# Two transformer layers mixing attention, convolution, retention and latent attention

A Trainium2 kernel in Tile, and a series of changes to it. Each change is traced through the code, then its result is given.

The kernel runs two layers over 512 tokens of 1024 channels, taking weight slabs through `ring` in the fixed sequence of `ORDER`. Operands are kept as high and low `F32R` parts, and `mm3` accumulates three products of them into PSUM tiles handed out by `pt` and `pp`. Attention and retention heads are Python generators whose stages `pipeline` interleaves, and after each step it calls a `between` function that places gate tiles, group norms and copies into `hh` and `hl`. ScalarE and VectorE take results out of PSUM, while GPSIMD does powers, masks and some products. The semaphores follow from the order in which the code touches each tile, and the buffer count of a tag bounds how many of its tiles are live.

## The inputs

The reference program's inputs, by name, type and shape:

~~~text
x: float32 [1, 512, 1024]
c: float32 [1, 1024]
ada_w: float32 [1, 1024, 6144]
ada_b: float32 [1, 6144]
pre_mix_g: float32 [1, 1024]
post_mix_g: float32 [1, 1024]
pre_ffn_g: float32 [1, 1024]
post_ffn_g: float32 [1, 1024]
w_in: float32 [1, 1024, 4608]
conv_w: float32 [1, 31, 512]
conv_b: float32 [1, 512]
conv_ln_g: float32 [1, 512]
conv_ln_b: float32 [1, 512]
w_conv_out: float32 [1, 512, 1024]
w_att_out: float32 [1, 512, 1024]
w_o: float32 [1, 1024, 1024]
w_ffn_in: float32 [1, 1024, 5632]
w_ffn_out: float32 [1, 2816, 1024]
positions_2: int32 [1, 512]
attn_norm_w_2: float32 [1, 1024]
w_in_2: float32 [1, 1024, 2464]
ret_gn_w_2: float32 [1, 512]
mla_q_norm_w_2: float32 [1, 256]
w_uq_2: float32 [1, 256, 768]
mla_kv_norm_w_2: float32 [1, 128]
w_ukv_2: float32 [1, 128, 1024]
w_out_2: float32 [1, 1024, 1024]
ffn_norm_w_2: float32 [1, 1024]
w_up_2: float32 [1, 1024, 5632]
conv_w_2: float32 [1, 3, 5632]
conv_b_2: float32 [1, 5632]
w_down_2: float32 [1, 2816, 1024]
final_norm_w_2: float32 [1024]
~~~

## The kernel

This version passes the check below. Parts that the changes do not touch are left out, as marked.

~~~python
from contextlib import ExitStack
import numpy as np
import concourse.bass as bass
import concourse.tile as tile
from concourse import mybir
F32 = mybir.dt.float32
F32R = mybir.dt.float32r
BF16 = mybir.dt.bfloat16
I32 = mybir.dt.int32
AF = mybir.ActivationFunctionType
ALU = mybir.AluOpType
AX = mybir.AxisListType
PSUM = bass.MemoryType.PSUM
D = 1024
S = 512
KB = 8
NT = 4
NH = 8
DFF = 2816
NF = DFF // 128
TAPS = 31
EPS = 1e-6
NEG = -1e30
PI = float(np.float32(np.pi))
TWO_PI = 2.0 * np.pi
INV_FREQ = [float.fromhex(t) for t in """
# ... lines 27 to 35 left out
VEC = (
# ... lines 37 to 41 left out
VOFF = {}
NVEC = 0
# ... lines 44 to 46 left out
ROWS = ("post_mix_g", "ga1", "post_ffn_g", "ga2", "final_norm_w_2")
C_ID, C_STRICT, C_CAUSAL, C_KDEC, C_QDEC, C_FREQ = 0, 128, 256, 384, 416, 448
NCONST = 480
ORDER = (
# ... lines 51 to 54 left out
STICK_FILL = (
# ... lines 56 to 58 left out
WIN_OF = {"q": 8, "k": 12}
ORDER += [("win", 8), ("win", 12)]
for _f in STICK_FILL:
    ORDER += [(n, m) if n == "gate" else ("win", WIN_OF[n] + m) for n, m in _f]
for _p in range(4):
    ORDER += [("gate", 2 * _p), ("gate", 2 * _p + 1), ("cout", _p), ("aout", _p)]
ORDER += [("wo", k) for k in range(8)]
for _m in range(NF):
    ORDER += [("fin", _m), ("fin", NF + _m)]
ORDER += [("fout", k) for k in range(NF)]
ORDER += [("c2", i) for i in range(4)]
for _g in (1, 0, 2):
    ORDER += [("win2", 4 * _g + i) for i in range(4)]
ORDER += [("rg", 0), ("rg", 1), ("uq", 0), ("uq", 1), ("ukv", 0), ("rg", 2), ("rg", 3)]
ORDER += [("wo2", k) for k in range(8)]
for _m in range(NF):
    ORDER += [("up", _m), ("up", NF + _m)]
ORDER += [("down", k) for k in range(NF)]
AOFF = (0, 512, 896, 1152)
AGRP = ((0,), (1,), (2, 3))
NST = 2
def build(tc, nc, a, stop=None):
    stacks = []
    def pool(name, bufs=1, side="left", **kw):
        s = ExitStack()
        p = s.enter_context(tc.tile_pool(name=name, bufs=bufs, side=side, reuse_waits="tile", **kw))
        stacks.append(s)
        return p, s
    def close(*ss):
        for s in ss:
            s.close()
    def finish():
        for s in reversed(stacks):
            s.close()
    def dumpit(name, ap):
        if name in a:
            nc.sync.dma_start(out=a[name], in_=ap)
# ... lines 96 to 101 left out
    def pt():
        ps_t = psT.tile([128, 512], F32, tag="t", name="ps_t")
        return ps_t
    def pp():
        ps_p = psP.tile([128, 512], F32, tag="p", name="ps_p")
        return ps_p
    vec = const.tile([128, NVEC], F32)
    cst = const.tile([128, NCONST], F32)
    identb = const.tile([128, 128], BF16)
    strictb = const.tile([128, 128], BF16)
    causalb = const.tile([128, 128], BF16)
    ones = const.tile([128, 128], F32)
    mhalf = const.tile([128, 8], F32)
    eps1k = const.tile([128, 1], F32)
    zero = const.tile([128, 1], F32)
    halfpi = const.tile([128, 1], F32)
    cact = const.tile([128, 8], F32)
    adab1 = const.tile([128, 48], F32)
    modA = const.tile([128, 2, 8], F32)
    modB = const.tile([128, 2, 8], F32)
    an32 = const.tile([128, 16], F32)
    lat = const.tile([128, 3], F32)
    cos2 = const.tile([128, NT, 64], F32)
    sin2 = const.tile([128, NT, 64], F32)
    cosp = const.tile([128, NT, 32], F32)
    sinp = const.tile([128, NT, 32], F32)
    hh = hpool.tile([128, KB, S], F32R)
    hl = hpool.tile([128, KB, S], F32R)
    ident = cst[:, C_ID:C_ID + 128]
    def vcol(name, i):
        o = VOFF[name] + i
        return vec[:, o:o + 1]
# ... lines 134 to 139 left out
    def emit_slab():
# ... lines 141 to 144 left out
        w_st = ring.tile([128, 1024], F32, tag="st", bufs=NST, name="w_st")
        w_hi = ring.tile([128, 1024], F32R, tag="hi", bufs=4, name="w_hi")
        w_lo = ring.tile([128, 1024], F32R, tag="lo", bufs=4, name="w_lo")
# ... lines 148 to 152 left out
    def prefetch(n):
        while W.nxt < min(len(ORDER), W.got + n):
            emit_slab()
    def slab(key, ahead=2):
        assert ORDER[W.got] == key, (ORDER[W.got], key)
        W.got += 1
        if W.nxt < W.got:
            emit_slab()
        prefetch(ahead)
        return W.ready.pop(key)
    def mm3(out, lh, ll, rh, rl, start, stop):
        nc.tensor.matmul(out=out, lhsT=lh, rhs=rh, start=start, stop=False)
        nc.tensor.matmul(out=out, lhsT=lh, rhs=rl, start=False, stop=False)
        nc.tensor.matmul(out=out, lhsT=ll, rhs=rh, start=False, stop=stop)
    def lo_of(out, src, hi, eng=None):
        (eng or nc.vector).tensor_tensor(out=out, in0=src, in1=hi.bitcast(F32), op=ALU.subtract)
    def mtile(ps, w, rh, rl, nk, width, c0=0, t0=0, t1=S):
        wh, wl = w
        for k in range(nk):
            c = k * width + c0
            mm3(
                ps[:, t0:t1], wh[:, c:c + 128], wl[:, c:c + 128],
                rh[:, k, t0:t1], rl[:, k, t0:t1], k == 0, k == nk - 1,
            )
    def transposes(ps, srcs):
        for j, s in enumerate(srcs):
            r = s.shape[1]
            nc.tensor.transpose(out=ps[:r, j * 128:(j + 1) * 128], in_=s, identity=ident)
    def rstd(ss0, ss1, n_eps):
        q = sm.tile([128, 1], F32, tag="q", name="q")
        if ss1 is None:
            nc.vector.tensor_tensor(out=q, in0=ss0, in1=n_eps, op=ALU.add)
        else:
            nc.vector.scalar_tensor_tensor(
                out=q, in0=ss0, scalar=ss1, in1=n_eps, op0=ALU.add, op1=ALU.add
            )
        r = sm.tile([128, 1], F32, tag="r", name="r")
        nc.gpsimd.tensor_tensor(out=r, in0=q, in1=mhalf[:, 0:1], op=ALU.pow)
        return r
    def sumsq(src, jp):
        ss = sm.tile([128, 1], F32, tag="ss", name="ss")
        junk = jp.tile([128, 1024], BF16, tag="junk", name="junk", bufs=1)
        n = src.shape[1]
        nc.scalar.activation(out=junk[:, :n], in_=src, func=AF.Square, accum_out=ss)
        return ss
    def norm_of(x_t, jp, xn):
        r = rstd(sumsq(x_t, jp), None, eps1k)
        nc.vector.tensor_scalar(out=xn, in0=x_t, scalar1=r, scalar2=None, op0=ALU.mult)
    def evac_h(ps, kb, t0, n, sc, bi, ep):
# ... lines 202 to 208 left out
        else:
            nc.scalar.activation(out=dh, in_=ps, func=AF.Identity, scale=sc, bias=bi)
            hf = ep.tile([128, 512], F32, tag="hf", name="hf", bufs=2)
# ... lines 212 to 214 left out
            lo_of(dl, hf[:, :n], dh, nc.gpsimd)
    def to_h(xns, t0, scale, bias, ep):
        n = len(xns) * 128
        for kb in range(KB):
            ps = pt()
            transposes(ps, [xn[:, kb * 128:(kb + 1) * 128] for xn in xns])
            evac_h(ps[:, :n], kb, t0, n, scale(kb), bias(kb) if bias else None, ep)
    def gemm_tok(keys, operand, ncols, resident, seg=1):
        halves = (ncols + 511) // 512
        w = ncols // halves
        banks = {}
        for tt in range(NT):
            for hf in range(halves):
                banks[tt, hf] = (pt if tt == 0 and halves == 2 else pp)()
        nk = len(keys)
        ws = {}
        def run(ks, tts, hfs=range(halves)):
            for kk in ks:
                wh, wl = ws[kk]
                for j in range(seg):
                    rh, rl = operand(kk * seg + j)
                    for tt in tts:
                        hs = slice(tt * 128, tt * 128 + 128)
                        for hf in hfs:
                            c = j * ncols + hf * w
                            mm3(
                                banks[tt, hf][:, :w], rh[:, hs], rl[:, hs], wh[:, c:c + w], wl[:, c:c + w],
                                kk == 0 and j == 0, kk == nk - 1 and j == seg - 1,
                            )
        for kk in range(nk - resident):
            ws[kk] = slab(keys[kk])
            run([kk], range(NT))
        tail = range(nk - resident, nk)
        for kk in tail:
            ws[kk] = slab(keys[kk], 2 if kk < nk - 1 else 0)
        for tt in range(NT):
            for hf in range(halves):
                run(tail, (tt,), (hf,))
            if tt == NT - 1:
                prefetch(2)
            yield tt, banks
    def h_operand(k):
        return hh[:, k, :], hl[:, k, :]
    def update(banks, tt, x_in, x_out, grow, bp):
# ... lines 259 to 264 left out
        for hf in range(2):
            cs = slice(512 * hf, 512 * hf + 512)
            y = bp.tile([128, 512], F32, tag="y", name="y", bufs=2)
# ... lines 268 to 273 left out
    def boundary(gen, x_in, x_out, grow, scale, bias, bp, after=None):
        xns = []
        for tt, banks in gen:
            xi, xo = x_in(tt), x_out(tt)
            update(banks, tt, xi, xo, grow, bp)
            if after:
                after(tt, xo)
            xn = bp.tile([128, D], F32, tag="xn", name="xn", bufs=3)
            norm_of(xo, bp, xn)
            xns.append(xn)
            if tt % 2:
                to_h(xns, 128 * tt - 128, scale, bias, bp)
                xns = []
    class ADA:
        pool, tag, bufs = ring, "st", NST
    def ada_acc(chunk, ap_):
        accs = []
        for hf in range(2):
            ad = ADA.pool.tile([128, 4, 256], F32, tag=ADA.tag, bufs=ADA.bufs, name="ad")
            nc.sync.dma_start(out=ad, in_=a["ada"][chunk][:, 4 * hf:4 * hf + 4, :])
            accs.append((ad, ap_.tile([128, 256], F32, tag=f"acc{hf}", name="acc", bufs=1)))
# ... lines 295 to 306 left out
    def ada_cols(i, kb, g_name, ap_):
        acc = ada_acc(8 * i + kb, ap_)
        ps = pt()
        for s in range(2):
            nc.tensor.matmul(
                out=ps[:, s:s + 1], lhsT=acc[:, s * 128:(s + 1) * 128], rhs=ones[:, 0:1], start=True, stop=True
            )
        sh, sc = 24 * i + kb, 24 * i + 8 + kb
        nc.vector.tensor_tensor(
            out=modB[:, i, kb:kb + 1], in0=ps[:, 0:1], in1=vcol("ada_b", sh), op=ALU.add
        )
        nc.vector.scalar_tensor_tensor(
            out=modA[:, i, kb:kb + 1], in0=ps[:, 1:2], scalar=adab1[:, sc:sc + 1], in1=vcol(g_name, kb),
            op0=ALU.add, op1=ALU.mult,
        )
    def ga_row(i, grow, ap_, q, gp=None):
        cs = slice(q * 256, (q + 1) * 256)
        gr = (gp or ap_).tile([128, 2, 256], F32, tag="gr", name="gr", bufs=1)
# ... lines 325 to 342 left out
    cacc = endp.tile([128, 4, S], F32)
    of = endp.tile([128, 4, S], F32)
    gat = endp.tile([128, 8, S], F32)
# ... lines 346 to 348 left out
    xs = xin.tile([128, NT, D], F32)
    pos = xin.tile([128, NT], I32)
# ... lines 351 to 378 left out
    def rotary():
        posf = xin.tile([128, NT], F32)
        ang = xin.tile([128, NT, 32], F32)
        rn = xin.tile([128, NT, 32], F32)
# ... lines 383 to 433 left out
    v1 = vpool.tile([128, NT, NH, 128], F32R)
    cpool, c_s = pool("cpool")
    upad = cpool.tile([128, 4, TAPS - 1 + S], F32)
# ... lines 437 to 440 left out
    def glu_evac(m, val, gate):
        sg = etmp.tile([128, S], F32, tag="sg", name="sg")
        nc.scalar.activation(out=sg, in_=gate, func=AF.Sigmoid)
        nc.vector.tensor_tensor(out=upad[:, m, TAPS - 1:], in0=sg, in1=val, op=ALU.mult)
    def conv_all():
# ... lines 446 to 460 left out
        for tt in range(NT):
            ps = pt()
            transposes(ps, [cacc[:, m, tt * 128:(tt + 1) * 128] for m in range(4)])
            st = sm.tile([128, 6], F32, tag="bst", name="st")
            mv = sm.tile([128, 2], F32, tag="bmv", name="mv")
            nc.vector.bn_stats(out=st, in_=ps)
            nc.vector.bn_aggr(out=mv, in_=st)
            q = sm.tile([128, 1], F32, tag="q", name="q")
            nc.vector.tensor_scalar(out=q, in0=mv[:, 1:2], scalar1=EPS, scalar2=None, op0=ALU.add)
            r = sm.tile([128, 1], F32, tag="r", name="r")
# ... lines 471 to 475 left out
        for m in range(4):
            ps = pt()
            transposes(ps, [upad[:, tt, TAPS - 1 + m * 128:TAPS - 1 + (m + 1) * 128] for tt in range(NT)])
            s = etmp.tile([128, S], F32, tag="sg", name="s")
# ... lines 480 to 495 left out
    conv = conv_all()
    def step(g, n=1):
        for _ in range(n):
            next(g, None)
    def evac_v(ps, vt):
        src = (ps if len(ps.shape) == 3 else ps.rearrange("p (h e) -> p h e", e=64))
        nc.scalar.copy(vt[:, :, 0:64], src)
        lo_of(vt[:, :, 64:128], src, vt[:, :, 0:64])
# ... lines 504 to 507 left out
    def halves_of(b):
        return slice(64 * b, 64 * b + 64), slice(64 - 64 * b, 128 - 64 * b)
    def evac_stat(ps, p):
        t = []
        for b in range(2):
            st = p.tile([128, S], F32R, tag=f"st{b}", name=f"st{b}")
            o, z = halves_of(b)
            nc.scalar.copy(st[o], ps[o])
            lo_of(st[z], ps[o], st[o])
            t.append(st)
        return t
    def evac_mov(ps, p):
        t = []
        ml = p.tile([128, S], F32R, tag="ml", name="ml")
        for b in range(2):
            mt = p.tile([128, S], F32R, tag=f"mv{b}", name=f"mv{b}")
            o, z = halves_of(b)
            nc.scalar.copy(mt[o], ps[o])
            nc.scalar.copy(mt[z], ps[o])
            lo_of(ml[o], ps[o], mt[o])
            t.append(mt)
        return t, ml
    def a_tiles(p):
        ah, al = {}, {}
        for g, n in enumerate((512, 384, 384)):
            ah[g] = p.tile([128, n], F32R, tag=f"ah{g}", name="ah", bufs=2)
            al[g] = p.tile([128, n], F32R, tag=f"al{g}", name="al", bufs=2)
        return ah, al
    def a_slice(at, kb, c0, n):
        g = min(kb, 2)
        c = (256 if kb == 3 else 0) + c0
        return at[g][:, c:c + n]
    def a_transposes(blocks, p):
        ah, al = a_tiles(p)
        for g, grp in enumerate(AGRP):
            ps = pt()
            srcs = [blocks[i][:, kb * 128:(kb + 1) * 128] for kb in grp for i in range(kb, NT)]
            transposes(ps, srcs)
            n = 128 * len(srcs)
            nc.scalar.copy(ah[g][:, :n], ps[:, :n])
            lo_of(al[g][:, :n], ps[:, :n], ah[g][:, :n])
        return ah, al
    def av(vt, h, at, bank=pt):
        ps = bank()
        for kb in range(NT):
            n = S - kb * 128
            for j in range(2):
                nc.tensor.matmul(
                    out=ps[:, kb * 128:S], lhsT=vt(kb, h), rhs=a_slice(at[j], kb, 0, n),
                    start=(kb == 0 and j == 0), stop=(kb == NT - 1 and j == 1),
                )
        return ps
    def combine(ps, h, dst, p):
        o, z = halves_of(h % 2)
        part = p.tile([128, S], F32, tag="part", name="part", bufs=1)
        nc.scalar.copy(part[o], ps[z])
        nc.vector.tensor_tensor(out=dst[o], in0=ps[o], in1=part[o], op=ALU.add)
    def stick_head(h):
        p, b = divmod(h, 2)
        o, _ = halves_of(b)
        qs, ks, kl = qk[p]
        blocks = []
        for i in range(NT):
            n = (i + 1) * 128
            qb = slice(i * 128, n)
            z = pp()
            nc.tensor.matmul(out=z[:, :n], lhsT=qs[b][:, qb], rhs=ks[b][:, :n], start=True, stop=False)
            nc.tensor.matmul(out=z[:, :n], lhsT=qs[b][o, qb], rhs=kl[o, :n], start=False, stop=False)
            nc.tensor.matmul(out=z[:, qb], lhsT=identb, rhs=strictb, start=False, stop=True)
            sp = apool.tile([128, n], F32, tag=f"sp{i}", name="sp")
            kp = apool.tile([128, S], F32, tag="kp", name="kp")
            nc.scalar.activation(out=kp[:, :n], in_=z[:, :n], func=AF.Sigmoid, scale=-0.125)
            nc.scalar.activation(out=sp, in_=z[:, :n], func=AF.Sigmoid, scale=0.125)
            nc.vector.tensor_tensor_scan(
                out=kp[:, :n][:, ::-1], data0=kp[:, :n][:, ::-1], data1=zero.broadcast_to([128, n]),
                initial=1.0, op0=ALU.mult, op1=ALU.add,
            )
            (nc.gpsimd if h < 6 else nc.vector).tensor_tensor(
                out=sp[:, 0:n - 1], in0=sp[:, 0:n - 1], in1=kp[:, 1:n], op=ALU.mult
            )
            blocks.append(sp)
        yield
        at = a_transposes(blocks, apool)
        yield
        combine(av(lambda kb, h: v1[:, kb, h, :], h, at), h, of[:, p, :], apool)
        yield
    def pipeline(heads, stages, between):
        n = len(heads)
        for t in range(n + stages - 1):
            for h in range(max(0, t - stages + 1), min(n, t + 1)):
                next(heads[h])
            between(t)
    def gate_tile(m):
        g = pp()
        mtile(g, slab(("gate", m)), hh, hl, KB, 128)
        return g
    qk = {}
    def qk_tile(n, p):
        ps = pp()
        mtile(ps, slab(("win", WIN_OF[n] + p)), hh, hl, KB, 128)
        if n == "q":
            qk[p] = (evac_stat(ps, qkp),)
        else:
            qk[p] += evac_mov(ps, qkp)
    def stick_between(t):
        for n, m in STICK_FILL[t] if t < len(STICK_FILL) else ():
            if n == "gate":
                g = gate_tile(m)
                nc.scalar.activation(out=gat[:, m - 8, :], in_=g, func=AF.Sigmoid)
            else:
                qk_tile(n, m)
            step(conv, 3)
        if t >= 5:
            ada_cols(1, t - 5, "pre_ffn_g", accp)
    qk_tile("q", 0)
    qk_tile("k", 0)
    pipeline([stick_head(h) for h in range(NH)], 3, stick_between)
    dumpit("d_o", of)
    dumpit("d_u2", cacc)
    close(a_s, qk_s, e_s, c_s, v_s)
    W.pool_lo = lambda n: False
    mpool, m_s = pool("mpool", side="right")
    mh = mpool.tile([128, KB, S], F32R)
    ml_ = mpool.tile([128, KB, S], F32R)
    spl, spl_s = pool("spl")
    u2h = spl.tile([128, 4, S], F32R)
    u2l = spl.tile([128, 4, S], F32R)
    oh = spl.tile([128, 4, S], F32R)
    ol = spl.tile([128, 4, S], F32R)
    mtmp, mt_s = pool("mtmp", 4)
    grow_p, _gs = pool("growp", side="right")
    ADA.pool, ADA.tag, ADA.bufs = mtmp, "ad", 2
    grow1 = grow_p.tile([128, D], F32)
    for p in range(4):
        gs = []
        for j in range(2):
            g = gate_tile(2 * p + j)
            sg = endp.tile([128, S], F32, tag="sg", name="sg", bufs=2) if p == 0 else mtmp.tile(
                [128, S], F32, tag="sg", name="sg"
            )
            nc.scalar.activation(out=sg, in_=g, func=AF.Sigmoid)
            gs.append(sg)
        if p == 0:
            for m in range(4):
                nc.scalar.copy(u2h[:, m, :], cacc[:, m, :])
                lo_of(u2l[:, m, :], cacc[:, m, :], u2h[:, m, :])
                nc.scalar.copy(oh[:, m, :], of[:, m, :])
                lo_of(ol[:, m, :], of[:, m, :], oh[:, m, :])
        cw = slab(("cout", p))
        for j in range(2):
            yc = pp()
            mtile(yc, cw, u2h, u2l, 4, 256, c0=128 * j)
            nc.vector.tensor_tensor(out=gs[j], in0=gs[j], in1=yc, op=ALU.mult)
        aw = slab(("aout", p))
        for j in range(2):
            m = 2 * p + j
            ya = pp()
            mtile(ya, aw, oh, ol, 4, 256, c0=128 * j)
            nc.vector.tensor_tensor(out=gat[:, m, :], in0=gat[:, m, :], in1=ya, op=ALU.mult)
            nc.gpsimd.tensor_tensor(out=gs[j], in0=gs[j], in1=gat[:, m, :], op=ALU.add)
            nc.scalar.copy(mh[:, m, :], gs[j])
            lo_of(ml_[:, m, :], gs[j], mh[:, m, :])
        for kb in ((5, 6), (7,), (), ())[p]:
            ada_cols(1, kb, "pre_ffn_g", accp)
        for q in ((0,), (1, 2), (3,), ())[p]:
            ga_row(0, grow1, accp, q, mtmp)
    dumpit("d_m", mh.bitcast(F32))
    ADA.pool, ADA.tag, ADA.bufs = ring, "st", NST
    close(mt_s, spl_s, endp_s)
    xpool, x_s = pool("xp")
    x1 = xpool.tile([128, NT, D], F32)
    nc.sync.dma_start(out=x1, in_=a["x"].rearrange("(t p) d -> p t d", p=128))
    bp, bp_s = pool("bp1")
    gen = gemm_tok([("wo", k) for k in range(8)], lambda k: (mh[:, k, :], ml_[:, k, :]), D, 4)
    x1t = lambda tt: x1[:, tt, :]
    boundary(
# ... lines 684 to 690 left out
    def ffn_in(tag, evac, extra=None, split=None):
# ... lines 692 to 700 left out
        for m in range(2, NF):
            if extra:
                extra(m)
            if m >= NF - 4:
                split(m - NF + 4)
            g = pp()
            mtile(g, slab((tag, m)), hh, hl, KB, 128)
            u = pp()
            mtile(u, slab((tag, NF + m)), hh, hl, KB, 128)
            evac(m, g, u)
    def g_operand(gf, gp):
        made = {}
        def get(k):
            if k not in made:
                gh = gp.tile([128, S], F32R, tag="gh", name="gh", bufs=6)
                gl = gp.tile([128, S], F32R, tag="gl", name="gl", bufs=6)
                nc.scalar.copy(gh, gf[:, k, :])
                lo_of(gl, gf[:, k, :], gh)
                made[k] = (gh, gl)
            return made[k]
        return get
    gpool, g_s = pool("gpool")
    gf = gpool.tile([128, NF, S], F32)
    grow2 = gpool.tile([128, D], F32)
    g1 = g_operand(gf, gpool)
    ftmp, f_s = pool("ftmp", 2)
    def evac1(m, g, u):
        sg = ftmp.tile([128, S], F32, tag="sg", name="sg")
        nc.scalar.activation(out=sg, in_=g, func=AF.Silu)
        nc.vector.tensor_tensor(out=gf[:, m, :], in0=sg, in1=u, op=ALU.mult)
    ad2, ad2_s = pool("ad2")
    ffn_in("fin", evac1, lambda m: ga_row(1, grow2, ad2, m // 4 - 1) if m in (4, 8, 12, 16) else None, g1)
    close(ad2_s, f_s)
    bp, bp_s = pool("bp2")
    gen = gemm_tok([("fout", k) for k in range(NF)], g1, D, 4)
    x2d = nc.dram_tensor("x2_spill", [S, D], F32, kind="Internal").ap()
    def spill(tt, xo):
        nc.gpsimd.dma_start(out=x2d[tt * 128:(tt + 1) * 128, :], in_=xo)
    boundary(gen, x1t, x1t, grow2, lambda kb: an32[:, kb:kb + 1], None, bp, after=spill)
    dumpit("d_x2", x1)
    close(bp_s, g_s, x_s)
# ... lines 742 to 744 left out
    kpe = lp.tile([128, NT, 1, 32], F32)
    of2 = lp.tile([128, 4, S], F32)
    rgt = lp.tile([128, 4, S], F32)
    vv, vv_s = pool("vv", 3, side="right")
    rp, rp_s = pool("rp", side="right")
    def v_quad():
        v_q = vv.tile([128, NT, 4, 128], F32R, tag="v", name="v_q")
        return v_q
    v3 = [v_quad() for _ in range(2)]
    cTh = rp.tile([128, 3, S], F32R)
    cTl = rp.tile([128, 3, S], F32R)
    rt, rt_s = pool("rt", 2, side="right")
    rqk, rqk_s = pool("rqk", side="right")
    rq = rqk.tile([128, NT, 512], F32)
    rk = rqk.tile([128, NT, 512], F32)
    def rope(dst, src, tc_, ts_, n, half, p, add_eng):
        sw = p.tile([128, n, 2 * half], F32, tag=f"sw{n * half}", name="sw", bufs=2)
        d2 = 2 * half
        nc.vector.tensor_tensor(
            out=sw[:, :, 0:half], in0=src[:, :, half:d2], in1=ts_[:, None, 0:half].broadcast_to([128, n, half]),
            op=ALU.mult,
        )
        nc.vector.tensor_tensor(
            out=sw[:, :, half:d2], in0=src[:, :, 0:half], in1=ts_[:, None, half:d2].broadcast_to([128, n, half]),
            op=ALU.mult,
        )
        nc.vector.tensor_tensor(
            out=dst, in0=src, in1=tc_[:, None, :].broadcast_to([128, n, d2]), op=ALU.mult
        )
        add_eng.tensor_tensor(out=dst, in0=dst, in1=sw, op=ALU.add)
    cp, cp_s = pool("cp")
    cT = cp.tile([128, NT, 384], F32)
    epsq = cp.tile([128, 2], F32)
    nc.vector.memset(epsq[:, 0:1], 256 * EPS)
    nc.vector.memset(epsq[:, 1:2], 128 * EPS)
    for tt, banks in gemm_tok([("c2", i) for i in range(4)], h_operand, 416, 4, seg=2):
        b = banks[tt, 0]
        for j, (c0, c1) in enumerate(((0, 256), (256, 384))):
# ... lines 783 to 788 left out
    def win2_group(gi):
        return gemm_tok([("win2", 4 * gi + i) for i in range(4)], h_operand, 512, 2, seg=2)
    def tok_rope(gen, dst):
        for tt, banks in gen:
            src = banks[tt, 0].rearrange("p (h e) -> p h e", e=64)
            rope(
                dst[:, tt, :].rearrange("p (h e) -> p h e", e=64), src, cos2[:, tt], sin2[:, tt], NH, 32, cp,
                nc.gpsimd,
            )
    tok_rope(win2_group(1), rk)
    for kb in range(3):
        ps = pt()
        transposes(ps, [cT[:, tt, kb * 128:(kb + 1) * 128] for tt in range(NT)])
        sc = lat[:, kb:kb + 1]
        nc.scalar.activation(out=cTh[:, kb, :], in_=ps, func=AF.Identity, scale=sc)
        nc.vector.scalar_tensor_tensor(
            out=cTl[:, kb, :], in0=ps, scalar=sc, in1=cTh[:, kb, :].bitcast(F32), op0=ALU.mult, op1=ALU.subtract
# ... lines 806 to 808 left out
    def ret_stack(p):
        ps = pt()
        transposes(ps, [rk[:, tt, p * 128:(p + 1) * 128] for tt in range(NT)])
        ks = evac_stat(ps, rt)
        ps = pt()
        transposes(ps, [rq[:, tt, p * 128:(p + 1) * 128] for tt in range(NT)])
        rstk[p] = (ks,) + evac_mov(ps, rt)
    gen = win2_group(2)
    def evac_v3(t):
        tt, banks = t
        for j in range(2):
            evac_v(banks[tt, 0][:, 256 * j:256 * j + 256], v3[j][:, tt])
    evac_v3(next(gen))
    ret_stack(0)
    for t in gen:
        evac_v3(t)
    dumpit("d_rq", rq)
    close(cp_s)
    gn, gn_s = pool("gn", 1)
    def ret_head(h):
        p, b = divmod(h, 2)
        o, _ = halves_of(b)
        ks, qs, ql = rstk[p]
        ah, al = a_tiles(rt)
        for kb in range(NT):
            n = S - kb * 128
            js = slice(kb * 128, (kb + 1) * 128)
            z = pp()
            nc.tensor.matmul(out=z[:, :n], lhsT=ks[b][:, js], rhs=qs[b][:, kb * 128:], start=True, stop=False)
            nc.tensor.matmul(out=z[:, :n], lhsT=ks[b][o, js], rhs=ql[o, kb * 128:], start=False, stop=True)
            sc = cst[:, C_KDEC + kb * 8 + h:C_KDEC + kb * 8 + h + 1]
            dh = a_slice(ah, kb, 0, n)
            dl = a_slice(al, kb, 0, n)
            nc.scalar.activation(out=dh, in_=z[:, :n], func=AF.Identity, scale=sc)
            nc.vector.scalar_tensor_tensor(
                out=dl, in0=z[:, :n], scalar=sc, in1=dh.bitcast(F32), op0=ALU.mult, op1=ALU.subtract
            )
            for d in (dh, dl):
                nc.gpsimd.affine_select(
                    out=d[:, 0:128], in_=d[:, 0:128], pattern=[[1, 128]], compare_op=ALU.is_ge, fill=0.0,
                    base=0, channel_multiplier=-1,
                )
        yield
        combine(av(lambda kb, h: v3[h // 4][:, kb, h % 4, :], h, (ah, al)), h, of2[:, p, :], rt)
        yield
    def group_norm(p):
        ps = pt()
        transposes(ps, [of2[:, p, tt * 128:(tt + 1) * 128] for tt in range(NT)])
        src = ps.rearrange("p (g e) -> p g e", e=64)
        mu = sm.tile([128, 8], F32, tag="mu", name="mu", bufs=2)
        nc.vector.tensor_reduce(out=mu, in_=src, axis=AX.X, op=ALU.add)
        nc.vector.tensor_scalar(out=mu, in0=mu, scalar1=1.0 / 64.0, scalar2=None, op0=ALU.mult)
        xc = gn.tile([128, 8, 64], F32, tag="xc", name="xc")
        nc.vector.tensor_tensor(out=xc, in0=src, in1=mu[:, :, None].broadcast_to([128, 8, 64]), op=ALU.subtract)
        sq = gn.tile([128, 8, 64], F32, tag="sq", name="sq")
        nc.scalar.activation(out=sq, in_=xc, func=AF.Square)
        va = sm.tile([128, 8], F32, tag="va", name="va", bufs=2)
        nc.vector.tensor_reduce(out=va, in_=sq, axis=AX.X, op=ALU.add)
        qd = cst[:, C_QDEC + 8 * p:C_QDEC + 8 * p + 8]
        nc.vector.tensor_tensor(out=va, in0=va, in1=qd, op=ALU.mult)
        nc.vector.tensor_tensor(out=va, in0=va, in1=qd, op=ALU.mult)
        nc.vector.tensor_scalar(out=va, in0=va, scalar1=1.0 / 64.0, scalar2=EPS, op0=ALU.mult, op1=ALU.add)
        rs = sm.tile([128, 8], F32, tag="rs", name="rs", bufs=2)
        nc.gpsimd.tensor_tensor(out=rs, in0=va, in1=mhalf, op=ALU.pow)
        nc.vector.tensor_tensor(out=rs, in0=rs, in1=qd, op=ALU.mult)
        nc.vector.tensor_tensor(out=xc, in0=xc, in1=rs[:, :, None].broadcast_to([128, 8, 64]), op=ALU.mult)
        yield
        ps = pt()
        transposes(ps, [xc[:, 2 * tt:2 * tt + 2, :].rearrange("p g e -> p (g e)") for tt in range(NT)])
        nc.vector.scalar_tensor_tensor(
            out=rgt[:, p, :], in0=ps, scalar=vcol("ret_gn_w_2", p), in1=rgt[:, p, :], op0=ALU.mult, op1=ALU.mult
        )
    def rg_tile(m):
        g = pp()
        mtile(g, slab(("rg", m)), hh, hl, KB, 128)
        nc.scalar.activation(out=rgt[:, m, :], in_=g, func=AF.Silu)
    lat_ = {}
    def open_latent():
        close(rqk_s)
        mla, lat_["mla_s"] = pool("mla")
        lat_["q"] = mla.tile([128, NT, NH, 96], F32, name="qtok")
        lat_["k"] = mla.tile([128, NT, NH, 96], F32, name="ktok")
        lat_["v"] = [v_quad() for _ in range(2)]
        lat_["mtp"], lat_["mtp_s"] = pool("mtp", 2)
    def latent_tile(tt):
        qtok, ktok, v2, mtp = (lat_[n] for n in ("q", "k", "v", "mtp"))
        if tt == 0:
            lat_["uq"] = [slab(("uq", 0), 1), slab(("uq", 1), 1)]
            lat_["uk"] = slab(("ukv", 0), 1)
        uq, uk = lat_["uq"], lat_["uk"]
        hs = slice(tt * 128, (tt + 1) * 128)
        nc.gpsimd.tensor_copy(ktok[:, tt, :, 64:96], kpe[:, tt].broadcast_to([128, NH, 32]))
        for hf in range(2):
            ps = pp()
            cs = slice(384 * hf, 384 * hf + 384)
            for k in range(2):
                mm3(ps[:, :384], cTh[:, k, hs], cTl[:, k, hs], uq[k][0][:, cs], uq[k][1][:, cs], k == 0, k == 1)
            src = ps[:, :384].rearrange("p (h e) -> p h e", e=96)
            dst = qtok[:, tt, 4 * hf:4 * hf + 4, :]
            nc.scalar.copy(dst[:, :, 0:64], src[:, :, 0:64])
            rope(dst[:, :, 64:96], src[:, :, 64:96], cosp[:, tt], sinp[:, tt], 4, 16, mtp, nc.gpsimd)
            ps = pp()
            cs = slice(512 * hf, 512 * hf + 512)
            mm3(ps, cTh[:, 2, hs], cTl[:, 2, hs], uk[0][:, cs], uk[1][:, cs], True, True)
            src = ps.rearrange("p (h e) -> p h e", e=128)
            nc.scalar.copy(ktok[:, tt, 4 * hf:4 * hf + 4, 0:64], src[:, :, 0:64])
            evac_v(src[:, :, 64:128], v2[hf][:, tt])
    gns = [group_norm(p) for p in range(4)]
    NORM_AT = ((4, 6), (6, 8), (9, 11), (11, 13))
    def norm_between(t):
        for g, at in zip(gns, NORM_AT):
            if t in at:
                next(g, None)
    def ret_between(t):
        if t % 2 == 0 and t // 2 + 1 < 4:
            ret_stack(t // 2 + 1)
        if t in (1, 3):
            rg_tile(t // 2)
        if t == 4:
            open_latent()
        if t >= 5:
            latent_tile(t - 5)
        norm_between(t)
    pipeline([ret_head(h) for h in range(NH)], 2, ret_between)
    close(rt_s, rp_s)
    qtok, ktok, v2, mla_s = (lat_[n] for n in ("q", "k", "v", "mla_s"))
    close(lat_["mtp_s"])
    mt, mt_s = pool("mt", 2)
    def mla_head(h):
        tr = []
        for j, src in enumerate((qtok, ktok)):
            ps = pp()
            transposes(ps, [src[:, tt, h, :] for tt in range(NT)])
            th = mt.tile([128, S], F32R, tag=f"th{j}", name="th")
            tl = mt.tile([128, S], F32R, tag=f"tl{j}", name="tl")
            nc.scalar.copy(th[:96], ps[:96])
            lo_of(tl[:96], ps[:96], th[:96])
            tr += [th, tl]
        qh, ql, kh, kl = tr
        yield
        blocks = []
        for i in range(NT):
            n = (i + 1) * 128
            qb = slice(i * 128, n)
            z = pp()
            mm3(z[:, :n], qh[:96, qb], ql[:96, qb], kh[:96, :n], kl[:96, :n], True, False)
            nc.tensor.matmul(out=z[:, qb], lhsT=identb, rhs=causalb, start=False, stop=True)
            nm = sm.tile([128, 1], F32, tag="nm", name="nm")
            nc.vector.tensor_reduce(out=nm, in_=z[:, :n], axis=AX.X, op=ALU.max, negate=True)
            sp = mt.tile([128, n], F32, tag=f"sp{i}", name="sp")
            l = sm.tile([128, 1], F32, tag="l", name="l")
            nc.scalar.activation(out=sp, in_=z[:, :n], func=AF.Exp, bias=nm, accum_out=l)
            rl = sm.tile([128, 1], F32, tag="rl", name="rl")
            nc.vector.reciprocal(out=rl, in_=l)
            nc.gpsimd.tensor_tensor(out=sp, in0=sp, in1=rl.broadcast_to([128, n]), op=ALU.mult)
            blocks.append(sp)
        yield
        at = a_transposes(blocks, mt)
        yield
        p = h // 2
        if h % 2 == 0:
            opair[p] = mt.tile([128, S], F32, tag="op", name="opr", bufs=2)
        combine(av(lambda kb, h: v2[h // 4][:, kb, h % 4, :], h, at, pp), h, opair[p], mt)
        if h % 2 == 1:
            nc.scalar.copy(hh[:, 4 + p, :], opair[p])
            lo_of(hl[:, 4 + p, :], opair[p], hh[:, 4 + p, :])
        yield
    opair = {}
    def mla_between(t):
        if t < 2:
            rg_tile(2 + t)
        norm_between(t + 9)
        if t >= 3 and t < 7:
            p = t - 3
            nc.scalar.copy(hh[:, p, :], rgt[:, p, :])
            lo_of(hl[:, p, :], rgt[:, p, :], hh[:, p, :], nc.gpsimd)
    pipeline([mla_head(h) for h in range(NH)], 4, mla_between)
    dumpit("d_ret", hh[:, 0:4, :].bitcast(F32))
    dumpit("d_mla", hh[:, 4:8, :].bitcast(F32))
    close(mt_s, mla_s, gn_s, lp_s, vv_s)
    x3p, x3_s = pool("x3p")
    x3 = x3p.tile([128, NT, D], F32)
    nc.gpsimd.dma_start(out=x3, in_=x2d.rearrange("(t p) d -> p t d", p=128))
    x3t = lambda tt: x3[:, tt, :]
    bp, bp_s = pool("bp3")
    gen = gemm_tok([("wo2", k) for k in range(8)], h_operand, D, 4)
    boundary(gen, x3t, x3t, None, lambda kb: an32[:, 8 + kb:9 + kb], None, bp)
    dumpit("d_x3", x3)
    close(bp_s)
    if stop == "x3":
        return finish()
    gpool, g_s = pool("gpool2")
    gf = gpool.tile([128, NF, S], F32)
    fnw = gpool.tile([128, D], F32)
    nc.gpsimd.dma_start(out=fnw, in_=a["rows"][4:5, :].broadcast_to([128, D]))
    nc.gpsimd.tensor_scalar(out=fnw, in0=fnw, scalar1=32.0, scalar2=0.0, op0=ALU.mult, op1=ALU.add)
    g2 = g_operand(gf, gpool)
    ftmp, f_s = pool("ftmp2", 2)
    def evac2(m, g, u):
        cs = []
        for j, ps in enumerate((g, u)):
            f = NF * j + m
            c = ftmp.tile([128, S], F32, tag=f"c{j}", name="c")
            nc.scalar.activation(
                out=c, in_=ps, func=AF.Identity, scale=vcol("conv_w_2", 2 * 2 * NF + f), bias=vcol("conv_b_2", f)
            )
            for t in (1, 0):
# ... lines 1016 to 1021 left out
        sg = ftmp.tile([128, S], F32, tag="sg", name="sg")
        nc.scalar.activation(out=sg, in_=cs[0], func=AF.Silu)
        nc.vector.tensor_tensor(out=gf[:, m, :], in0=sg, in1=cs[1], op=ALU.mult)
    ffn_in("up", evac2, None, g2)
    close(f_s)
    bp, bp_s = pool("bp4")
    gen = gemm_tok([("down", k) for k in range(NF)], g2, D, 4)
    for tt, banks in gen:
        x_t = x3[:, tt, :]
        ss = []
        for hf in range(2):
            cs = slice(512 * hf, 512 * hf + 512)
            nc.vector.tensor_tensor(out=x_t[:, cs], in0=banks[tt, hf], in1=x_t[:, cs], op=ALU.add)
            ss.append(sumsq(x_t[:, cs], bp))
        r = rstd(ss[0], ss[1], eps1k)
        ot = bp.tile([128, D], F32, tag="ot", name="ot", bufs=2)
        for hf in range(2):
            cs = slice(512 * hf, 512 * hf + 512)
            nc.vector.scalar_tensor_tensor(
                out=ot[:, cs], in0=x_t[:, cs], scalar=r, in1=fnw[:, cs], op0=ALU.mult, op1=ALU.mult
            )
            (nc.sync if hf else nc.scalar).dma_start(out=a["out"][tt * 128:(tt + 1) * 128, cs], in_=ot[:, cs])
    finish()
def _slab_t(w, tiles):
    k, n = w.shape
    w4 = w.reshape(k // 128, 128, n // 128, 128)
    return np.ascontiguousarray(w4.transpose(2, 1, 0, 3)[tiles]).reshape(len(tiles), 128, k)
def _slab_k(w, seg):
    k, n = w.shape
    return np.ascontiguousarray(w.reshape(k // (128 * seg), seg, 128, n).transpose(0, 2, 1, 3)).reshape(
        k // (128 * seg), 128, seg * n
    )
def _cols(v):
    v = np.asarray(v)
    return np.ascontiguousarray(v.reshape(-1, 128).T)
# ... lines 1057 to 1114 left out
def kernel(**inputs):
# ... lines 1116 to 1120 left out
    for n, v in arrays.items():
        aps[n] = nc.dram_tensor("in_" + n, v.shape, mybir.dt.from_np(v.dtype), kind="ExternalInput").ap()
    aps["out"] = nc.dram_tensor("out_0", (S, D), F32, kind="ExternalOutput").ap()
# ... lines 1124 to 1128 left out
~~~

## The check

Each version is built for the chip and then run in the instruction-level simulator with its race detector on. The run must end, and the outputs must be finite and agree with the reference within bounds. A version can fail by a data race (a PSUM bank conflict among them), a semaphore race, a deadlock, NaN or inf, wrong values, a read of memory that it has not written, or a refusal by the build. The simulator fills memory that was never written with NaN and refuses most reads of bytes that still belong to an earlier tile. Tile gives a tile its slot at its first write; tiles of one tag take their slots in the order in which the code first writes them, while other ready work may be reordered; a deadlock over slots is found when the kernel is built.

## Change 1, to the kernel above

~~~diff
--- before.py
+++ after.py
@@ -70,7 +70,8 @@
 for _g in (1, 0, 2):
     ORDER += [("win2", 4 * _g + i) for i in range(4)]
 ORDER += [("rg", 0), ("rg", 1), ("uq", 0), ("uq", 1), ("ukv", 0), ("rg", 2), ("rg", 3)]
-ORDER += [("wo2", k) for k in range(8)]
+WO2 = (0, 1, 4, 5, 6, 2, 3, 7)
+ORDER += [("wo2", k) for k in WO2]
 for _m in range(NF):
     ORDER += [("up", _m), ("up", NF + _m)]
 ORDER += [("down", k) for k in range(NF)]
@@ -591,11 +592,12 @@
         yield
         combine(av(lambda kb, h: v1[:, kb, h, :], h, at), h, of[:, p, :], apool)
         yield
-    def pipeline(heads, stages, between):
+    def pipeline(heads, order, between):
         n = len(heads)
-        for t in range(n + stages - 1):
-            for h in range(max(0, t - stages + 1), min(n, t + 1)):
-                next(heads[h])
+        for t in range(n + len(order) - 1):
+            for s in order:
+                if 0 <= t - s < n:
+                    next(heads[t - s])
             between(t)
     def gate_tile(m):
         g = pp()
@@ -621,7 +623,7 @@
             ada_cols(1, t - 5, "pre_ffn_g", accp)
     qk_tile("q", 0)
     qk_tile("k", 0)
-    pipeline([stick_head(h) for h in range(NH)], 3, stick_between)
+    pipeline([stick_head(h) for h in range(NH)], (2, 1, 0), stick_between)
     dumpit("d_o", of)
     dumpit("d_u2", cacc)
     close(a_s, qk_s, e_s, c_s, v_s)
@@ -758,7 +760,7 @@
     rq = rqk.tile([128, NT, 512], F32)
     rk = rqk.tile([128, NT, 512], F32)
     def rope(dst, src, tc_, ts_, n, half, p, add_eng):
-        sw = p.tile([128, n, 2 * half], F32, tag=f"sw{n * half}", name="sw", bufs=2)
+        sw = p.tile([128, n, 2 * half], F32, tag=f"sw{n * half}", name="sw", bufs=2 if n == NH else 1)
         d2 = 2 * half
         nc.vector.tensor_tensor(
             out=sw[:, :, 0:half], in0=src[:, :, half:d2], in1=ts_[:, None, 0:half].broadcast_to([128, n, half]),
@@ -858,7 +860,7 @@
         mu = sm.tile([128, 8], F32, tag="mu", name="mu", bufs=2)
         nc.vector.tensor_reduce(out=mu, in_=src, axis=AX.X, op=ALU.add)
         nc.vector.tensor_scalar(out=mu, in0=mu, scalar1=1.0 / 64.0, scalar2=None, op0=ALU.mult)
-        xc = gn.tile([128, 8, 64], F32, tag="xc", name="xc")
+        xc = gn.tile([128, 8, 64], F32, tag="xc", name="xc", bufs=2)
         nc.vector.tensor_tensor(out=xc, in0=src, in1=mu[:, :, None].broadcast_to([128, 8, 64]), op=ALU.subtract)
         sq = gn.tile([128, 8, 64], F32, tag="sq", name="sq")
         nc.scalar.activation(out=sq, in_=xc, func=AF.Square)
@@ -878,10 +880,18 @@
         nc.vector.scalar_tensor_tensor(
             out=rgt[:, p, :], in0=ps, scalar=vcol("ret_gn_w_2", p), in1=rgt[:, p, :], op0=ALU.mult, op1=ALU.mult
         )
-    def rg_tile(m):
-        g = pp()
-        mtile(g, slab(("rg", m)), hh, hl, KB, 128)
-        nc.scalar.activation(out=rgt[:, m, :], in_=g, func=AF.Silu)
+    def rg_tiles():
+        for m in range(4):
+            w = slab(("rg", m))
+            for t0 in (0, 256):
+                g = pp()
+                ts = slice(t0, t0 + 256)
+                mtile(g, w, hh, hl, KB, 128, 0, t0, t0 + 256)
+                nc.scalar.activation(
+                    out=rgt[:, m, ts], in_=g[:, ts], func=AF.Silu if m < 2 else AF.Identity
+                )
+                yield
+    rg = rg_tiles()
     lat_ = {}
     def open_latent():
         close(rqk_s)
@@ -914,7 +924,7 @@
             nc.scalar.copy(ktok[:, tt, 4 * hf:4 * hf + 4, 0:64], src[:, :, 0:64])
             evac_v(src[:, :, 64:128], v2[hf][:, tt])
     gns = [group_norm(p) for p in range(4)]
-    NORM_AT = ((4, 6), (6, 8), (9, 11), (11, 13))
+    NORM_AT = ((4, 6), (6, 8), (9, 18), (11, 18))
     def norm_between(t):
         for g, at in zip(gns, NORM_AT):
             if t in at:
@@ -922,14 +932,14 @@
     def ret_between(t):
         if t % 2 == 0 and t // 2 + 1 < 4:
             ret_stack(t // 2 + 1)
-        if t in (1, 3):
-            rg_tile(t // 2)
+        if t < 4:
+            step(rg)
         if t == 4:
             open_latent()
         if t >= 5:
             latent_tile(t - 5)
         norm_between(t)
-    pipeline([ret_head(h) for h in range(NH)], 2, ret_between)
+    pipeline([ret_head(h) for h in range(NH)], (1, 0), ret_between)
     close(rt_s, rp_s)
     qtok, ktok, v2, mla_s = (lat_[n] for n in ("q", "k", "v", "mla_s"))
     close(lat_["mtp_s"])
@@ -966,23 +976,22 @@
         at = a_transposes(blocks, mt)
         yield
         p = h // 2
-        if h % 2 == 0:
-            opair[p] = mt.tile([128, S], F32, tag="op", name="opr", bufs=2)
-        combine(av(lambda kb, h: v2[h // 4][:, kb, h % 4, :], h, at, pp), h, opair[p], mt)
-        if h % 2 == 1:
-            nc.scalar.copy(hh[:, 4 + p, :], opair[p])
-            lo_of(hl[:, 4 + p, :], opair[p], hh[:, 4 + p, :])
+        combine(av(lambda kb, h: v2[h // 4][:, kb, h % 4, :], h, at, pp), h, of2[:, p, :], mt)
         yield
-    opair = {}
     def mla_between(t):
-        if t < 2:
-            rg_tile(2 + t)
+        if t in RG_AT:
+            step(rg)
+        if t == 9:
+            nc.scalar.activation(out=rgt[:, 2:4, :], in_=rgt[:, 2:4, :], func=AF.Silu)
         norm_between(t + 9)
-        if t >= 3 and t < 7:
-            p = t - 3
-            nc.scalar.copy(hh[:, p, :], rgt[:, p, :])
-            lo_of(hl[:, p, :], rgt[:, p, :], hh[:, p, :], nc.gpsimd)
-    pipeline([mla_head(h) for h in range(NH)], 4, mla_between)
+        for p in SPLIT_AT.get(t, ()):
+            src = rgt[:, p, :] if p < 4 else of2[:, p - 4, :]
+            nc.scalar.copy(hh[:, p, :], src)
+            lo_of(hl[:, p, :], src, hh[:, p, :], nc.gpsimd if t < 10 else nc.vector)
+    RG_AT = (0, 1, 3, 5)
+    SPLIT_AT = {6: (0, 1), 7: (4,), 8: (5,), 9: (6,), 10: (2, 3, 7)}
+    MLA_ORDER = (0, 1, 2, 3)
+    pipeline([mla_head(h) for h in range(NH)], MLA_ORDER, mla_between)
     dumpit("d_ret", hh[:, 0:4, :].bitcast(F32))
     dumpit("d_mla", hh[:, 4:8, :].bitcast(F32))
     close(mt_s, mla_s, gn_s, lp_s, vv_s)
@@ -991,7 +1000,7 @@
     nc.gpsimd.dma_start(out=x3, in_=x2d.rearrange("(t p) d -> p t d", p=128))
     x3t = lambda tt: x3[:, tt, :]
     bp, bp_s = pool("bp3")
-    gen = gemm_tok([("wo2", k) for k in range(8)], h_operand, D, 4)
+    gen = gemm_tok([("wo2", k) for k in WO2], lambda i: h_operand(WO2[i]), D, 4)
     boundary(gen, x3t, x3t, None, lambda kb: an32[:, 8 + kb:9 + kb], None, bp)
     dumpit("d_x3", x3)
     close(bp_s)
~~~

The change moves the MLA output into `of2`, halves the `rg` tiles, defers the `Silu` of `rgt[:, 2:4, :]`, reorders the MLA stages and `wo2` slabs, and changes buffer counts and norm times. Two things are to be checked: whether each `SPLIT_AT` write to `hh` follows the last `rg` read of `hh` and its source's final write, and whether two slots per `mt` tag suffice under `MLA_ORDER`.

`rg_tiles` yields eight times. `ret_between` takes four at steps 0 to 3 and `RG_AT = (0, 1, 3, 5)` takes the rest, so the last `mtile` reading `hh` stands at MLA step 5, and the first key of `SPLIT_AT` is 6. Rows 0 and 1 of `rgt` get their products at retention steps 6 and 8. Head h ends at step h + 3, so rows 0 to 3 of `of2` are final at steps 4, 6, 8 and 10; they are copied at 7, 8, 9 and 10, after the stages of the step. Rows 2 and 3 of `rgt` take `Silu`, then both products, at step 9 and are copied at 10. Each write comes last. The norms read rows 0 to 3 of `of2` at retention steps 4 and 6 and MLA steps 0 and 2, before heads 0 to 7 overwrite them at MLA steps 3 to 10.

`mt` is opened with two buffers. Under `(0, 1, 2, 3)` head t writes `th` and `tl` before head t-1 reads its own, while head t-2 was read at step t-1: two live. The count is equal for `sp{i}` across stages 1 and 2, and for `ah` and `al` across stages 2 and 3. The two norms open from step 2 to 9 hold the two `xc` slots.

Verdict: it passes the check.

Result: the version passed the check.

## Change 2, on top of change 1

~~~diff
--- before.py
+++ after.py
@@ -924,7 +924,7 @@
             nc.scalar.copy(ktok[:, tt, 4 * hf:4 * hf + 4, 0:64], src[:, :, 0:64])
             evac_v(src[:, :, 64:128], v2[hf][:, tt])
     gns = [group_norm(p) for p in range(4)]
-    NORM_AT = ((4, 6), (6, 8), (9, 18), (11, 18))
+    NORM_AT = ((4, 6), (6, 8), (9, 11), (11, 13))
     def norm_between(t):
         for g, at in zip(gns, NORM_AT):
             if t in at:
~~~

The change moves the second parts of `group_norm(2)` and `group_norm(3)` from step 18 to steps 11 and 13 of `NORM_AT`. Two things are to be checked: whether both halves of `rgt[:, 3, :]` are written before `group_norm(3)` multiplies into it, and whether the `Silu` over `rgt[:, 2:4, :]` is applied to the gate alone, before either product is formed.

`RG_AT = (0, 1, 3, 5)` fills row 2 of `rgt` at steps 0 and 1, columns 0 to 255 of row 3 at step 3, and columns 256 to 511 at step 5. `norm_between(t + 9)` meets 13 at step 4. There the second part of `group_norm(3)` takes `in1=rgt[:, p, :]`, all 512 columns. Dependences follow code order, so this read waits for the activation of step 3, and the one of step 5 becomes a later writer behind it. Columns 256 to 511 are therefore read before their first write; they hold fill or bytes of an earlier tile. A chip is harmed too, since step 5 then puts the bare gate over that half.

The `Silu` over `rgt[:, 2:4, :]` stands at step 9, but 11 is met at step 2, where row 2 becomes a product. `Silu` then acts on products: a second fault, of values. It is met later, because that `Silu` also reads row 3 and so follows the write of `group_norm(3)`, while the bad read stops the run.

Verdict: it reads memory that it has not written, or goes out of bounds.

Result: the version read memory that it had not written, or went out of bounds.

~~~text
RuntimeError: Attempt to read data for sbuf tensor rgt_6155 (id: 902) accessed memory that's potentially conflicting with
  - x1_3109 (line 680, 
~~~

## Change 3, to the kernel above

~~~diff
--- before.py
+++ after.py
@@ -914,7 +914,7 @@
             nc.scalar.copy(ktok[:, tt, 4 * hf:4 * hf + 4, 0:64], src[:, :, 0:64])
             evac_v(src[:, :, 64:128], v2[hf][:, tt])
     gns = [group_norm(p) for p in range(4)]
-    NORM_AT = ((4, 6), (6, 8), (9, 11), (11, 13))
+    NORM_AT = ((4, 6), (6, 8), (9, 18), (11, 18))
     def norm_between(t):
         for g, at in zip(gns, NORM_AT):
             if t in at:
~~~

The change moves the second parts of `group_norm(2)` and `group_norm(3)` from steps 11 and 13 of `NORM_AT` to step 18. Two things are to be checked: whether the single `xc` slot in `gn` is released by `group_norm(2)` before `group_norm(3)` first writes its own `xc`, and whether `rgt[:, 2, :]` and `rgt[:, 3, :]` hold their normalised products when `mla_between` copies them into `hh`.

`gn` is opened by `pool("gn", 1)`, so `xc` has one slot. `group_norm(2)` fills it at MLA step 0 and reads it last in the transposes of its second part, which 18 = t + 9 puts at step 9. `group_norm(3)` asks for the slot at step 2, so its first write waits and keeps its `ps` bank from `pt`. `gemm_tok` with two halves opens two `pt` tiles at once, so a second bank serves the heads and the transposes of `group_norm(2)`, which need nothing from `group_norm(3)`. The wait ends, and no circle forms.

`rg_tile(2 + t)` writes the `Silu` gates of rows 2 and 3 at steps 0 and 1. `if t >= 3 and t < 7:` with `p = t - 3` copies row 2 at step 5 and row 3 at step 6, each once. The `scalar_tensor_tensor` that multiplies in the normalised values comes at step 9, behind those reads.

So `hh` and `hl` hold bare gates in rows 2 and 3, and the `wo2` product takes them through `h_operand`. All of that memory was written, so the run ends with wrong numbers.

Verdict: it gives wrong values.

Result: the version gave wrong values.

~~~text
output 0 (1, 512, 1024): relative error 8.912e-01 (under 2e-2 is asked for); farthest at (0, 154, 768): 26.24897575378418 for -10.412732124328613
~~~

## Change 4, on top of change 1

This one passes the check and is taken as given; later changes start from it.

~~~diff
--- before.py
+++ after.py
@@ -70,8 +70,7 @@
 for _g in (1, 0, 2):
     ORDER += [("win2", 4 * _g + i) for i in range(4)]
 ORDER += [("rg", 0), ("rg", 1), ("uq", 0), ("uq", 1), ("ukv", 0), ("rg", 2), ("rg", 3)]
-WO2 = (0, 1, 4, 5, 6, 2, 3, 7)
-ORDER += [("wo2", k) for k in WO2]
+ORDER += [("wo2", k) for k in range(8)]
 for _m in range(NF):
     ORDER += [("up", _m), ("up", NF + _m)]
 ORDER += [("down", k) for k in range(NF)]
@@ -760,7 +759,7 @@
     rq = rqk.tile([128, NT, 512], F32)
     rk = rqk.tile([128, NT, 512], F32)
     def rope(dst, src, tc_, ts_, n, half, p, add_eng):
-        sw = p.tile([128, n, 2 * half], F32, tag=f"sw{n * half}", name="sw", bufs=2 if n == NH else 1)
+        sw = p.tile([128, n, 2 * half], F32, tag=f"sw{n * half}", name="sw", bufs=2)
         d2 = 2 * half
         nc.vector.tensor_tensor(
             out=sw[:, :, 0:half], in0=src[:, :, half:d2], in1=ts_[:, None, 0:half].broadcast_to([128, n, half]),
@@ -860,7 +859,7 @@
         mu = sm.tile([128, 8], F32, tag="mu", name="mu", bufs=2)
         nc.vector.tensor_reduce(out=mu, in_=src, axis=AX.X, op=ALU.add)
         nc.vector.tensor_scalar(out=mu, in0=mu, scalar1=1.0 / 64.0, scalar2=None, op0=ALU.mult)
-        xc = gn.tile([128, 8, 64], F32, tag="xc", name="xc", bufs=2)
+        xc = gn.tile([128, 8, 64], F32, tag="xc", name="xc")
         nc.vector.tensor_tensor(out=xc, in0=src, in1=mu[:, :, None].broadcast_to([128, 8, 64]), op=ALU.subtract)
         sq = gn.tile([128, 8, 64], F32, tag="sq", name="sq")
         nc.scalar.activation(out=sq, in_=xc, func=AF.Square)
@@ -887,9 +886,7 @@
                 g = pp()
                 ts = slice(t0, t0 + 256)
                 mtile(g, w, hh, hl, KB, 128, 0, t0, t0 + 256)
-                nc.scalar.activation(
-                    out=rgt[:, m, ts], in_=g[:, ts], func=AF.Silu if m < 2 else AF.Identity
-                )
+                nc.scalar.activation(out=rgt[:, m, ts], in_=g[:, ts], func=AF.Silu)
                 yield
     rg = rg_tiles()
     lat_ = {}
@@ -924,7 +921,7 @@
             nc.scalar.copy(ktok[:, tt, 4 * hf:4 * hf + 4, 0:64], src[:, :, 0:64])
             evac_v(src[:, :, 64:128], v2[hf][:, tt])
     gns = [group_norm(p) for p in range(4)]
-    NORM_AT = ((4, 6), (6, 8), (9, 18), (11, 18))
+    NORM_AT = ((4, 6), (6, 8), (9, 11), (11, 16))
     def norm_between(t):
         for g, at in zip(gns, NORM_AT):
             if t in at:
@@ -978,19 +975,16 @@
         p = h // 2
         combine(av(lambda kb, h: v2[h // 4][:, kb, h % 4, :], h, at, pp), h, of2[:, p, :], mt)
         yield
+    MLA_ORDER = (0, 1, 3, 2)
     def mla_between(t):
-        if t in RG_AT:
+        if t < 8 and t % 2 == 0:
             step(rg)
-        if t == 9:
-            nc.scalar.activation(out=rgt[:, 2:4, :], in_=rgt[:, 2:4, :], func=AF.Silu)
         norm_between(t + 9)
-        for p in SPLIT_AT.get(t, ()):
-            src = rgt[:, p, :] if p < 4 else of2[:, p - 4, :]
-            nc.scalar.copy(hh[:, p, :], src)
-            lo_of(hl[:, p, :], src, hh[:, p, :], nc.gpsimd if t < 10 else nc.vector)
-    RG_AT = (0, 1, 3, 5)
-    SPLIT_AT = {6: (0, 1), 7: (4,), 8: (5,), 9: (6,), 10: (2, 3, 7)}
-    MLA_ORDER = (0, 1, 2, 3)
+        if t >= 8:
+            for p in ((0, 1), (2, 3), (4, 5, 6, 7))[t - 8]:
+                src = rgt[:, p, :] if p < 4 else of2[:, p - 4, :]
+                nc.scalar.copy(hh[:, p, :], src)
+                lo_of(hl[:, p, :], src, hh[:, p, :], nc.gpsimd if p % 2 else nc.vector)
     pipeline([mla_head(h) for h in range(NH)], MLA_ORDER, mla_between)
     dumpit("d_ret", hh[:, 0:4, :].bitcast(F32))
     dumpit("d_mla", hh[:, 4:8, :].bitcast(F32))
@@ -1000,7 +994,7 @@
     nc.gpsimd.dma_start(out=x3, in_=x2d.rearrange("(t p) d -> p t d", p=128))
     x3t = lambda tt: x3[:, tt, :]
     bp, bp_s = pool("bp3")
-    gen = gemm_tok([("wo2", k) for k in WO2], lambda i: h_operand(WO2[i]), D, 4)
+    gen = gemm_tok([("wo2", k) for k in range(8)], h_operand, D, 4)
     boundary(gen, x3t, x3t, None, lambda kb: an32[:, 8 + kb:9 + kb], None, bp)
     dumpit("d_x3", x3)
     close(bp_s)
~~~

## Change 5, on top of change 4

~~~diff
--- before.py
+++ after.py
@@ -921,7 +921,7 @@
             nc.scalar.copy(ktok[:, tt, 4 * hf:4 * hf + 4, 0:64], src[:, :, 0:64])
             evac_v(src[:, :, 64:128], v2[hf][:, tt])
     gns = [group_norm(p) for p in range(4)]
-    NORM_AT = ((4, 6), (6, 8), (9, 11), (11, 16))
+    NORM_AT = ((4, 6), (6, 8), (9, 11), (11, 13))
     def norm_between(t):
         for g, at in zip(gns, NORM_AT):
             if t in at:
~~~

The change moves the second part of `group_norm(3)` from step 16 to step 13 of `NORM_AT`. Two things are to be checked: whether the `xc` slot passes from `group_norm(2)` to `group_norm(3)` only after its last read, and whether both `rg_tiles` halves of `rgt[:, 3, :]` are written before the `scalar_tensor_tensor` of `group_norm(3)` reads and overwrites that row.

`xc` has one slot in `gn`. Value 11 falls on MLA step 2 for both norms, and the `zip` reaches `gns[2]` first. The transposes of `group_norm(2)` read the old `xc`, then `group_norm(3)` makes its first write and waits for them. Its own transposes now come at step 4, where it is the last of the four norms to use the slot. The slot passes on correctly.

`if t < 8 and t % 2 == 0:` steps `rg` at 0 and 2 for row 2, at 4 for columns 0 to 255 of row 3, and at 6 for columns 256 to 511. Value 13 falls on step 4, right after the third of these. The `scalar_tensor_tensor` there takes `in1=rgt[:, p, :]` with p = 3, which is 512 columns, while 256 have been written. Code order makes the activation of step 6 a later writer, so nothing holds the read back for it.

The upper half is read before its first write, and the simulator stops there. On a chip step 6 would then lay the bare gate over that half, losing the norm.

Verdict: it reads memory that it has not written, or goes out of bounds.

Result: the version read memory that it had not written, or went out of bounds.

~~~text
RuntimeError: Attempt to read data for sbuf tensor rgt_6155 (id: 902) accessed memory that's potentially conflicting with
  - x1_3109 (line 679, 
~~~
